# A change to a kernel

A Trainium2 kernel in raw Bass for eight cores. Each change is traced through the code before it is run; then its result is given, and at the end why.

## The inputs

From the reference program:

~~~python
D_MODEL = 2048
BATCH = 4
SEQ = 2048
DEPTH = 1
DEC_BATCH = 128
DEC_SEQ = 4
PAST_LEN = 16384
PAGE_SIZE = 128
MEM_LEN = 256
EPS = 1e-6
CONV_WIDTH = 3
D_CONV = D_MODEL // 2
D_GLA = D_MODEL - D_CONV
GLA_HEADS = 4
GLA_DV = D_GLA // GLA_HEADS
GLA_DK = GLA_DV // 2
GLA_RANK = 16
GLA_TAU = 16.0
GLA_CHUNK = 64
X_HEADS = 4
X_HD = D_MODEL // X_HEADS
D_FF = 5632
SIZES_IN = (D_CONV, D_CONV, D_CONV, GLA_HEADS * GLA_DK, GLA_HEADS * GLA_DK,
            GLA_HEADS * GLA_DV, GLA_HEADS * GLA_DV, GLA_RANK)
N_IN = sum(SIZES_IN)
kernel_name = "hymba_conv_gla_memxattn_convffn_step"
def setup_inputs(seed: int = 0) -> dict:
    key = jax.random.key(seed)
    ks = iter(jax.random.split(key, 40))
    def nrm(shape, scale):
        return jax.random.normal(next(ks), shape, jnp.float32) * scale
    def gain(shape):
        return 1.0 + nrm(shape, 0.02)
    L = DEPTH
    return {
        "x_prompt": nrm((BATCH, SEQ, D_MODEL), 1.0),
        "x_sample": nrm((DEC_BATCH, DEC_SEQ, D_MODEL), 1.0),
        "mem_prompt": nrm((BATCH, MEM_LEN, D_MODEL), 1.0),
        "cache_conv": nrm((L, DEC_BATCH, CONV_WIDTH - 1, D_CONV), 0.5),
        "state_gla": nrm((L, DEC_BATCH, GLA_HEADS, GLA_DK, GLA_DV), 0.3),
        "cache_ffn": nrm((L, DEC_BATCH, CONV_WIDTH - 1, D_FF), 1.0),
        "cache_mem_k": nrm((L, DEC_BATCH, MEM_LEN, X_HEADS, X_HD), 1.0),
        "cache_mem_v": nrm((L, DEC_BATCH, MEM_LEN, X_HEADS, X_HD), 1.0),
        "norm_mix": gain((L, D_MODEL)),
        "w_in": nrm((L, D_MODEL, N_IN), D_MODEL ** -0.5),
        "conv_w": nrm((L, CONV_WIDTH, D_CONV), CONV_WIDTH ** -0.5),
        "w_gate2": nrm((L, GLA_RANK, GLA_HEADS * GLA_DK), GLA_RANK ** -0.5),
        "b_gate": nrm((L, GLA_HEADS * GLA_DK), 0.1),
        "gla_norm": gain((L, D_GLA)),
        "w_out": nrm((L, D_MODEL, D_MODEL), D_MODEL ** -0.5),
        "norm_x": gain((L, D_MODEL)),
        "norm_mem": gain((L, D_MODEL)),
        "w_xq": nrm((L, D_MODEL, D_MODEL), D_MODEL ** -0.5),
        "w_xk": nrm((L, D_MODEL, D_MODEL), D_MODEL ** -0.5),
        "w_xv": nrm((L, D_MODEL, D_MODEL), D_MODEL ** -0.5),
        "w_xo": nrm((L, D_MODEL, D_MODEL), D_MODEL ** -0.5),
        "norm_ffn": gain((L, D_MODEL)),
        "w_ffn_gate": nrm((L, D_MODEL, D_FF), D_MODEL ** -0.5),
        "w_ffn_up": nrm((L, D_MODEL, D_FF), D_MODEL ** -0.5),
        "ffn_conv_w": nrm((L, CONV_WIDTH, D_FF), CONV_WIDTH ** -0.5),
        "ffn_conv_b": nrm((L, D_FF), 0.02),
        "w_ffn_down": nrm((L, D_FF, D_MODEL), D_FF ** -0.5),
        "norm_final": gain((D_MODEL,)),
    }
~~~

## The kernel

This version passes the check below. Parts that the changes do not touch are left out, as marked.

~~~python
import numpy as np
from contextlib import ExitStack
import concourse.bass as bass
import concourse.mybir as mybir
from concourse.bass_utils import run_bass_kernel_spmd
F32 = mybir.dt.float32
BF16 = mybir.dt.bfloat16
ALU = mybir.AluOpType
AF = mybir.ActivationFunctionType
AX = mybir.AxisListType
D = 2048
KC = 16
NT = 1092
NP = 1020
C3 = [(0, 364), (364, 728), (728, 1092)]
C3P = [(0, 340), (340, 680), (680, 1020)]
NSEQ = 16
DFF = 5632
FC = 44
EPS = 1e-6
QSC = 128 ** -0.5
XSC = 512 ** -0.5
TILES = [(0, 68)] + [(68 + 128 * i, 128) for i in range(8)]
TILESP = [(128 * i, min(128, NP - 128 * i)) for i in range(8)]
FG = [(0, 4), (4, 12), (12, 20), (20, 28), (28, 36), (36, 44)]
ESZ = {F32: 4, BF16: 2}
G8 = 8
NGR = 229376 // G8
UNIT = 2048
GI = dict(mix=0, x=1, mem=2, ffn=3, fin=4)
CF_AT = {}
CF_N = 0
# ... lines 33 to 35 left out
CB_N = 384 + NT
CLAST = [(0, 448), (448, 896), (896, 1092)]
class Sched:
    def __init__(self, nc, es):
# ... lines 40 to 42 left out
        self.sems = [es.enter_context(nc.semaphore('sem_' + k)) for k in ['pe', 'act', 'dve', 'pool']]
        self.pools = {'w': (4, 20), 's': (20, 52)}
        self.ns = 52
        self.sems += [es.enter_context(nc.semaphore('dsem%d' % i)) for i in range(4, self.ns)]
# ... lines 47 to 56 left out
        free = 1
# ... lines 58 to 82 left out
    def merged(self, aps):
        sp = sorted({s for a in aps if a is not None for s in self.spans(a)})
        out = []
        for l, h in sp:
            if out and l <= out[-1][1] and (l < NGR) == (out[-1][0] < NGR):
                out[-1][1] = max(out[-1][1], h)
            else:
                out.append([l, h])
        return out
    def wait(self, eng, s, v):
        if self.know[eng][s] >= v:
            return
        self.engs[eng].wait_ge(self.sems[s], int(v))
        self.know[eng][s] = v
        i = v // 16 - 1 if s >= 4 else v - 1
        np.maximum(self.know[eng], self.snap[s][i], out=self.know[eng])
# ... lines 99 to 114 left out
        def sn(s):
            v = need[s]
            return self.snap[s][v // 16 - 1 if s >= 4 else v - 1]
# ... lines 118 to 120 left out
    def commit(self, eng, s, v, rs, ws):
        self.snap[s].append(self.know[eng].copy())
        for l, h in ws:
            self.W[:, l:h] = 0
            self.R[:, l:h] = 0
            self.W[s, l:h] = v
        for l, h in rs:
            self.R[s, l:h] = v
    def op(self, eng, fn, r=(), w=()):
        rs, ws = self.merged(r), self.merged(w)
        self.sync(eng, rs, ws)
        s = self.src[eng]
        fn().then_inc(self.sems[s], 1)
        self.val[s] += 1
        self.commit(eng, s, int(self.val[s]), rs, ws)
    def mms(self, items):
        pe = self.nc.tensor
        def fn():
            last = None
            for (o, l, r, st, sp) in items:
                last = pe.matmul(o, lhsT=l, rhs=r, start=st, stop=sp, skip_group_check=True)
            return last
        self.op('pe', fn, r=[x[1] for x in items] + [x[2] for x in items], w=[x[0] for x in items])
    def trs(self, items):
        pe = self.nc.tensor
        def fn():
            last = None
            for (o, i, ident) in items:
                last = pe.transpose(out=o, in_=i, identity=ident)
            return last
        self.op('pe', fn, r=[x[1] for x in items] + [x[2] for x in items], w=[x[0] for x in items])
    def dma(self, eng, out, in_, dst=None, src=None):
        pool = 'w' if eng == 'pool' else 's'
        lo, hi = self.pools[pool]
# ... lines 155 to 163 left out
        self.commit(eng, s, int(self.val[s]), rs, ws)
    def load(self, eng, out, in_):
        self.dma(eng, out, in_, dst=out)
    def store(self, eng, out, in_):
        self.dma(eng, out, in_, src=in_)
    def finish(self):
        for s in range(self.ns):
            if self.val[s] > 0:
                self.wait('sp', s, int(self.val[s]))
class Ring:
    def __init__(self, S, ws, units):
        self.S = S
        self.ws = ws
        self.units = units
        self.q = []
        self.issued = 0
        self.used = 0
        self.head = 0
        self.live = {}
    def add(self, src, *shape):
        self.q.append((src, shape))
    def need(self, i):
        n = 1
        for x in self.q[i][1]:
            n *= x
        return n, -(-n // UNIT)
    def pump(self):
        while self.issued < len(self.q):
# ... lines 192 to 201 left out
            self.issued += 1
    def get(self):
        i = self.used
        self.used += 1
        assert i < self.issued, "no room for a slab"
        n, u = self.need(i)
        at = self.live[i][0]
        shape = self.q[i][1]
        flat = self.ws[:, at * UNIT:at * UNIT + n]
        names = ['a', 'b', 'c'][:len(shape)]
        if len(shape) == 1:
            return i, flat
        return i, flat.rearrange("p (%s) -> p %s" % (' '.join(names), ' '.join(names)), **dict(zip(names, shape)))
    def free(self, i):
        del self.live[i]
        self.pump()
def build():
    nc = bass.Bass("TRN2", target_bir_lowering=False)
    es = ExitStack()
    S = Sched(nc, es)
    pe, act, dve, pool, sp = nc.tensor, nc.scalar, nc.vector, nc.gpsimd, nc.sync
    def din(name, shape):
        return nc.dram_tensor(name, shape, F32, kind="ExternalInput").ap()
    def dout(name, shape):
        return nc.dram_tensor(name, shape, F32, kind="ExternalOutput").ap()
    x_all = din("x_all", [D, NT])
    x_pre = din("x_pre", [D, NP])
# ... lines 229 to 238 left out
    w_k = din("w_k", [4, 128, KC * 128])
    w_q = din("w_q", [4, 128, KC * 128])
    w_v = din("w_v", [4, 128, KC * 256])
# ... lines 242 to 254 left out
    o_mk = dout("o_mk", [D, 256])
    o_mv = dout("o_mv", [256, D])
    o_gla_s = dout("o_gla_s", [NSEQ, 128, 1024])
    B0 = (nc.sbuf_base + 63) // 64 * 64
    TOP = nc.sbuf_usable_end
    OFF = {}
    def at(name, shape, dt, off):
        n = ESZ[dt]
        for x in shape[1:]:
            n *= x
        assert off % 32 == 0 and off + n <= TOP, (name, off, n, TOP)
        t = nc.alloc_sbuf_tensor_at("s_" + name, shape, dt, offset=off)
        S.base[t.name] = ('sb', off)
        OFF[name] = off
        return t
    def r32(x):
        return (x + 31) // 32 * 32
    def stack(off, specs):
        out = {}
        for name, shape, dt in specs:
            out[name] = at(name, shape, dt, off)
            n = ESZ[dt]
            for x in shape[1:]:
                n *= x
            off = r32(off + n)
        return out, off
    def ps(name, shape, bank):
        t = es.enter_context(nc.psum_tensor(name, shape, F32))
        S.base[t.name] = ('ps', bank * 2048)
        return t
    P, off = stack(B0, [("identb", [128, 128], BF16), ("onesb", [128, 128], BF16), ("onesf", [128, 128], F32),
                        ("cf", [128, CF_N], F32), ("stat", [128, 64], F32)])
    RAo = r32(off)
    RBo = RAo + 34944
    RHo = RBo + 34944
    WSo = RHo + 69888
    Xo = WSo + 6 * 4096
    Eo = Xo + 8192
    Zo = Eo + 16384
    RA = at("RA", [128, KC, NT], BF16, RAo)
    RB = at("RB", [128, KC, NT], BF16, RBo)
    RH = at("RH", [128, KC, NT], F32, RHo)
    WS = at("ws", [128, 8 * UNIT], BF16, WSo)
    identb, onesb, onesf, cf, stat = P["identb"], P["onesb"], P["onesf"], P["cf"], P["stat"]
    ring = Ring(S, WS, 6)
    def cfv(name):
        a, n = CF_AT[name]
        return cf[:, a:a + n]
    gains = cfv("gains").rearrange("p (g c) -> p g c", g=5)
    convw = cfv("convw").rearrange("p (k c) -> p k c", k=3)
    fcw = cfv("fcw").rearrange("p (k c) -> p k c", k=3)
# ... lines 306 to 309 left out
    selm = cfv("selm")
    pa = ps("pa", [128, 3, 512], 0)
    pb = ps("pb", [128, 3, 512], 3)
    pc = ps("pc", [128, 512], 6)
    pd = ps("pd", [128, 512], 7)
    SETS = [pa, pb]
    pcb = pc[:].bitcast(BF16)
    pdb = pd[:].bitcast(BF16)
    def v3(pset, w=364, n=128):
        return pset[0:n, :, 0:w]
    def t3(t, c=3):
        return t.rearrange("p (c t) -> p c t", c=c)
    def A_(out, in_, func, scale=None, bias=None, accum=None, extra=()):
        kw = {}
        rd = [in_] + list(extra)
        if scale is not None:
            kw['scale'] = scale
            if not isinstance(scale, float):
                rd.append(scale)
        if bias is not None:
            kw['bias'] = bias
            if not isinstance(bias, float):
                rd.append(bias)
        wr = [out]
        if accum is not None:
            kw['accum_out'] = accum
            wr.append(accum)
        S.op('act', lambda: act.activation(out=out, in_=in_, func=func, **kw), r=rd, w=wr)
    def AC(out, in_):
        S.op('act', lambda: act.copy(out=out, in_=in_), r=[in_], w=[out])
    def TT(out, a, b, op, eng='dve'):
        e = dve if eng == 'dve' else pool
        S.op(eng, lambda: e.tensor_tensor(out=out, in0=a, in1=b, op=op), r=[a, b], w=[out])
    def TS(out, a, s1, op0, s2=None, op1=None, eng='dve'):
        e = dve if eng == 'dve' else pool
        rd = [a] + [x for x in (s1, s2) if x is not None and not isinstance(x, float)]
        kw = dict(scalar1=s1, scalar2=s2, op0=op0)
        if op1 is not None:
            kw['op1'] = op1
        S.op(eng, lambda: e.tensor_scalar(out=out, in0=a, **kw), r=rd, w=[out])
    def STT(out, a, s, b, op0, op1):
        rd = [a, b] + ([] if isinstance(s, float) else [s])
        S.op('dve', lambda: dve.scalar_tensor_tensor(out=out, in0=a, scalar=s, in1=b, op0=op0, op1=op1), r=rd, w=[out])
    def RCP(out, a):
        S.op('dve', lambda: dve.reciprocal(out=out, in_=a), r=[a], w=[out])
    MUL, ADD = ALU.mult, ALU.add
    def unit(pset, wl, xT, ncol=128, nk=KC, order='c', chunks=C3, ks=None):
        ks = list(range(nk)) if ks is None else ks
        if order == 'c':
            for ci, (a, b) in enumerate(chunks):
                S.mms([(pset[0:ncol, ci, 0:b - a], wl(k), xT(k)[:, a:b], k == ks[0], k == ks[-1]) for k in ks])
        else:
            for k in ks:
                unit_k(pset, wl, xT, k, k == ks[0], k == ks[-1], ncol, chunks)
    def unit_k(pset, wl, xT, k, first, last, ncol=128, chunks=C3):
        S.mms([(pset[0:ncol, ci, 0:b - a], wl(k), xT(k)[:, a:b], first, last) for ci, (a, b) in enumerate(chunks)])
    def xa(k):
        return RA[:, k, :]
    def stats(acc, chunks, banks, ln_out, rs_out, rs2_out=None):
        for ci, (a, b) in enumerate(chunks):
            bk = banks[ci % len(banks)]
            S.mms([(bk[:, 0:b - a], onesf[:, :], acc[:, a:b], True, True)])
            A_(ln_out[:, a:b], bk[:, 0:b - a], AF.Ln, scale=1.0 / D, bias=EPS)
        n = chunks[-1][1]
        if rs2_out is not None:
            A_(rs_out[:, 0:n], ln_out[:, 0:n], AF.Exp, scale=-0.5)
            A_(rs2_out[:, 0:n], ln_out[:, 0:n], AF.Exp, scale=-1.0)
        else:
            A_(rs_out[:, 0:n], ln_out[:, 0:n], AF.Exp, scale=-0.5)
    Z, zoff = stack(Zo, [("maskC", [128, 128], BF16), ("mask0", [128, 128], BF16), ("smask", [128, NT], BF16),
                         ("wg2", [16, 512], BF16), ("g1T", [16, NT], BF16), ("g1Tp", [16, NP], BF16),
                         ("expL", [128, 4, 25], F32), ("Sst", [128, 4, 256], F32), ("Sbb", [128, 2, 1024], BF16),
                         ("rcol", [128, 32], F32), ("pcc", [128, 8, 32], F32), ("utl", [128, 8, 34], F32),
                         ("memz", [128, 3, 256], BF16), ("wg1", [128, KC, 16], BF16)])
    maskC, mask0, smask, wg2, g1T, g1Tp = Z["maskC"], Z["mask0"], Z["smask"], Z["wg2"], Z["g1T"], Z["g1Tp"]
    expL, Sst, Sbb_t, rcol, pcc, utl, memz = Z["expL"], Z["Sst"], Z["Sbb"], Z["rcol"], Z["pcc"], Z["utl"], Z["memz"]
    Sbb = [Sbb_t[:, i, :].rearrange("p (h v) -> p h v", h=4) for i in range(2)]
    qt = at("qt", [128, 4, NT], BF16, RHo)
    kt = at("kt", [128, 4, NT], BF16, RHo + 8736)
    vt = at("vt", [128, 9, 1024], BF16, RHo + 17472)
    rstd = at("rstd", [128, NT], F32, RHo + 35904)
    rstd2 = at("rstd2", [128, NT], F32, RHo + 40288)
    R2 = RHo + 44672
    scr = [at("scr%d" % i, [128, NT], F32, R2 + 4384 * i) for i in range(4)]
    rstdp = at("rstdp", [128, NP], F32, R2 + 17536)
    khTp = at("khTp", [128, NP], BF16, R2 + 21632)
    rstdm = at("rstdm", [128, 256], F32, R2 + 23680)
    memt_t = at("memt", [128, 1, 256], BF16, R2 + 24704)
    khp = at("khp", [128, 8, 128], BF16, Xo)
    vp = at("vp", [128, 8, 256], BF16, Xo + 2048)
    ostg = at("ostg", [128, 2, 256], F32, Xo + 6144)
    mema = at("mema", [128, 8, 256], BF16, RHo + 40288)
    memb = at("memb", [128, 4, 256], BF16, RBo + 32640)
    memT = [mema[:, k, :] for k in range(8)] + [memb[:, k, :] for k in range(4)] + [memz[:, k, :] for k in range(3)] + [memt_t[:, 0, :]]
    mkT = at("mkT", [128, KC, 256], BF16, Eo)
    mvb = at("mvb", [128, 2, D], BF16, Eo + 8192)
    xTp = at("xTp", [128, KC, NP], BF16, RBo)
    stg = [at("stg%d" % i, [128, 2, NT], F32, RHo + 8736 * i) for i in range(4)]
    sqs = [at("sqs%d" % i, [128, 2, NT], F32, R2 + 8736 * i) for i in range(2)]
    acc0 = at("acc0", [128, NT], F32, R2 + 17536)
    lnb = at("lnb", [128, NT], F32, RHo + 40288)
    stgp = [at("stgp%d" % i, [128, NP], F32, Eo + 4096 * i) for i in range(4)]
    sqp = [at("sqp%d" % i, [128, NP], F32, Xo + 4096 * i) for i in range(2)]
    memst = at("memst", [128, KC, 256], F32, Eo)
    memsq = at("memsq", [128, 4, 256], F32, Xo)
    with nc.allow_non_contiguous_dma(reason="small constant loads"):
        S.load('sp', cf[:, :], cf_d)
        S.load('pool', identb[:, :], cb_d[:, 0:128])
        S.load('pool', wg2[:, :], wg2_d)
        S.load('pool', maskC[:, :], cb_d[:, 128:256])
        S.load('pool', mask0[:, :], cb_d[:, 256:384])
        S.load('pool', smask[:, :], cb_d[:, 384:384 + NT])
    S.load('pool', Z['wg1'][:, :, :], w_g1.rearrange('p (k n) -> p k n', k=KC))
    S.op('dve', lambda: dve.memset(onesb[:, :], 1.0), w=[onesb[:, :]])
    S.op('dve', lambda: dve.memset(onesf[:, :], 1.0), w=[onesf[:, :]])
    TS(negb, negb, -1.0, MUL)
    wg1 = Z["wg1"]
    NMEM = [3, 3, 3, 3]
    mem_src = [(w_xk, c) for c in range(8)] + [(w_xv, c) for c in range(8)]
    mi = 0
    for h in range(4):
        ring.add(w_k[h], KC, 128)
        ring.add(w_q[h], KC, 128)
        ring.add(w_v[h], KC, 256)
        for _ in range(NMEM[h]):
            ring.add(mem_src[mi][0][mem_src[mi][1]], KC, 256)
            mi += 1
    for j in range(4):
        ring.add(mem_src[mi][0][mem_src[mi][1]], KC, 256)
        ring.add(w_r[j], KC, 256)
        mi += 1
    for j in range(8):
        ring.add(w_conv[j], 3, KC, 128)
    for j in range(8):
        ring.add(w_out[j], KC, 256)
    for j in range(2):
        ring.add(w_xq[j], KC, 256)
    CORD = [list('KKFKKFVVVV')] * 3 + [list('KFKFKFKFVVVV')]
    for h in range(4):
        cnt = dict(K=0, V=0, F=0)
        for o in CORD[h]:
            n = cnt[o]
            cnt[o] += 1
            if o == 'K':
                ring.add(cmk_d[h, n], 16, 256)
            elif o == 'V':
                ring.add(cmv_d[h, n], 8, 512)
            elif h < 3:
                ring.add(w_xq[2 * (h + 1) + n], KC, 256)
            else:
                ring.add(w_xo[0, n], 8, 512)
    for q4 in range(4):
        ring.add(w_xo[1, q4], 8, 512)
    di = 0
    for gi, (f0, f1) in enumerate(FG):
        ng = f1 - f0
        if gi == 0:
            ring.add(w_fgu[f0], 2, KC, 128)
        for c in range(f0 + 1, f1):
            ring.add(w_fgu[c], 2, KC, 128)
        if gi + 1 < len(FG):
            ring.add(w_fgu[f1], 2, KC, 128)
        for q in range(ng // 2):
            ring.add(w_fd[di], ng, 4096 // ng)
            di += 1
    ring.pump()
    x_r = x_all.rearrange("(k p) t -> p k t", p=128)
    for p in range(8):
        st = stg[p % 4]
        sq = sqs[p % 2]
        S.load('sp', st[:, :, :], x_r[:, 2 * p:2 * p + 2, :])
        A_(sq[:, :, :], st[:, :, :], AF.Square)
        A_(RA[:, 2 * p, :], st[:, 0, :], AF.Copy, scale=gains[:, 0, 2 * p:2 * p + 1])
        TS(RA[:, 2 * p + 1, :], st[:, 1, :], gains[:, 0, 2 * p + 1:2 * p + 2], MUL)
        if p == 0:
            TT(acc0[:, :], sq[:, 0, :], sq[:, 1, :], ADD)
        else:
            TT(acc0[:, :], acc0[:, :], sq[:, 0, :], ADD)
            TT(acc0[:, :], acc0[:, :], sq[:, 1, :], ADD)
    ik, wk = ring.get()
    for k in range(KC):
        unit_k(pa, lambda kk: wg1[:, kk, :], xa, k, k == 0, k == KC - 1, ncol=16)
        unit_k(pb, lambda kk: wk[:, kk, :], xa, k, k == 0, k == KC - 1)
    stats(acc0, C3, [pc, pd], lnb, rstd)
    def rcols(row, tiles, c0):
        S.mms([(pd[0:n, i:i + 1], row[0:1, a:a + n], onesf[0:1, 0:1], True, True) for i, (a, n) in enumerate(tiles)])
        for i, (a, n) in enumerate(tiles):
            if n < 128:
                AC(rcol[0:n, c0 + i:c0 + i + 1], pd[0:n, i:i + 1])
        full = [i for i, (a, n) in enumerate(tiles) if n == 128]
        AC(rcol[:, c0 + full[0]:c0 + full[-1] + 1], pd[:, full[0]:full[-1] + 1])
    rcols(rstd, TILES, 0)
    TT(t3(g1T[:, :]), v3(pa, 364, 16), t3(rstd[0:16, :]), MUL)
    def gate(h, gT, chunks, dst, n):
        for ci, (a, b) in enumerate(chunks):
            bank = (pc, pd)[ci % 2]
            S.mms([(bank[:, 0:b - a], wg2[:, h * 128:(h + 1) * 128], gT[:, a:b], True, True)])
            A_(dst[:, a:b], bank[:, 0:b - a], AF.Exp, scale=-1.0, bias=negb[:, h:h + 1])
        A_(dst[:, 0:n], dst[:, 0:n], AF.Ln, scale=1.0, bias=1.0)
    def scan(dst, m, src):
        S.op('dve', lambda: dve.tensor_tensor_scan(out=dst, data0=m, data1=src, initial=0.0, op0=MUL, op1=ADD),
             r=[m, src], w=[dst])
    def gate_main(h):
        gate(h, g1T, C3, scr[0], NT)
        scan(scr[0][:, :], smask[:, :], scr[0][:, :])
        for (e0, c, st_, n) in ((0, 195, 128, 8), (8, 67, 1, 1), (9, 3, 4, 16)):
            A_(expL[:, h, e0:e0 + n], scr[0][:, c:c + st_ * (n - 1) + 1:st_], AF.Exp, scale=-1.0 / 16)
        A_(scr[1][:, :], scr[0][:, :], AF.Exp, scale=1.0 / 16)
        TT(scr[1][:, :], scr[1][:, :], rstd[:, :], MUL)
        A_(scr[2][:, :], scr[0][:, :], AF.Exp, scale=-1.0 / 16)
        TT(scr[2][:, :], scr[2][:, :], rstd[:, :], MUL)
    def gate_pre(h):
        gate(h, g1Tp, C3P, scr[3], NP)
        scan(scr[3][:, 0:NP], onesf[:, 0:1].broadcast_to([128, NP]), scr[3][:, 0:NP])
        nb = stat[:, 0:1]
        TS(nb, scr[3][:, NP - 1:NP], -1.0 / 16, MUL)
        A_(scr[3][:, 0:NP], scr[3][:, 0:NP], AF.Exp, scale=1.0 / 16, bias=nb)
        TT(scr[3][:, 0:NP], scr[3][:, 0:NP], rstdp[:, :], MUL)
    vb = [0]
    def v_tiles(wv, xT, tiles, c0, out):
        for p in range(0, len(tiles), 2):
            bank = (pc, pd)[vb[0] % 2]
            vb[0] += 1
            for i, (a, n) in enumerate(tiles[p:p + 2]):
                S.mms([(bank[0:n, i * 256:(i + 1) * 256], xT[:, k, a:a + n], wv[:, k, :], k == 0, k == KC - 1) for k in range(KC)])
            for i, (a, n) in enumerate(tiles[p:p + 2]):
                A_(out(p + i)[0:n], bank[0:n, i * 256:(i + 1) * 256], AF.Copy, scale=rcol[0:n, c0 + p + i:c0 + p + i + 1])
    mem_n = [0]
    mb = [0]
    def mem_slab():
        c = mem_n[0]
        mem_n[0] += 1
        i, w = ring.get()
        for j in range(2):
            bank = (pc, pd)[mb[0] % 2]
            so = mb[0] % 2
            mb[0] += 1
            if c < 8:
                blk = 2 * c + j
                S.mms([(bank[:, 0:256], w[:, k, j * 128:(j + 1) * 128], memT[k], k == 0, k == KC - 1) for k in range(KC)])
                TT(ostg[:, so, :], bank[:, 0:256], rstdm[:, :], MUL)
                AC(mkT[:, blk, :], ostg[:, so, :])
                S.store('sp', o_mk[blk * 128:(blk + 1) * 128, :], ostg[:, so, :])
            else:
                cc = c - 8
                S.mms([(bank[:, 0:256], memT[k][:, j * 128:(j + 1) * 128], w[:, k, :], k == 0, k == KC - 1) for k in range(KC)])
                A_(ostg[:, so, :], bank[:, 0:256], AF.Copy, scale=rcol[:, 20 + j:21 + j])
                AC(mvb[:, j, cc * 256:(cc + 1) * 256], ostg[:, so, :])
                S.store('sp', o_mv[j * 128:(j + 1) * 128, cc * 256:(cc + 1) * 256], ostg[:, so, :])
        ring.free(i)
    def xpa(k):
        return xTp[:, k, :]
    gate_main(0)
    TT(t3(kt[:, 0, :]), v3(pb), t3(scr[1][:, :]), MUL)
    iq, wq_ = ring.get()
    unit(pa, lambda k: wq_[:, k, :], xa)
    STT(t3(qt[:, 0, :]), v3(pa), QSC, t3(scr[2][:, :]), MUL, MUL)
    ring.free(iq)
    iv, wv_ = ring.get()
    v_tiles(wv_, RA, TILES, 0, lambda t: vt[:, t, 0:256])
    for k in range(KC):
        sb_ = stgp[k % 4]
        sq = sqp[k % 2]
        S.load('sp', sb_[:, :], x_pre[k * 128:(k + 1) * 128, :])
        A_(sq[:, :], sb_[:, :], AF.Square)
        if k % 2 == 0:
            A_(xTp[:, k, :], sb_[:, :], AF.Copy, scale=gains[:, 0, k:k + 1])
        else:
            TS(xTp[:, k, :], sb_[:, :], gains[:, 0, k:k + 1], MUL)
        if k == 0:
            TS(acc0[:, 0:NP], sq[:, :], 1.0, MUL)
        else:
            TT(acc0[:, 0:NP], acc0[:, 0:NP], sq[:, :], ADD)
        unit_k(pa, lambda kk: wg1[:, kk, :], xpa, k, k == 0, k == KC - 1, 16, C3P)
        unit_k(pb, lambda kk: wk[:, kk, :], xpa, k, k == 0, k == KC - 1, 128, C3P)
    ring.free(ik)
    stats(acc0, C3P, [pc, pd], rstdp, rstdp)
    rcols(rstdp, TILESP, 9)
    TT(t3(g1Tp[:, :]), v3(pa, 340, 16), t3(rstdp[0:16, :]), MUL)
    S.load('sp', memst[:, :, :], mem.rearrange("p (k m) -> p k m", k=KC))
    gate_pre(0)
    TT(t3(khTp[:, :]), v3(pb, 340), t3(scr[3][:, 0:NP]), MUL)
    for q in range(4):
        A_(memsq[:, :, :], memst[:, 4 * q:4 * q + 4, :], AF.Square)
        for k in range(4):
            if q == 0 and k == 0:
                TS(rstdm[:, :], memsq[:, 0, :], 1.0, MUL)
            else:
                TT(rstdm[:, :], rstdm[:, :], memsq[:, k, :], ADD)
    for k in range(KC):
        if k % 2:
            TS(memT[k], memst[:, k, :], gains[:, 2, k:k + 1], MUL)
        else:
            A_(memT[k], memst[:, k, :], AF.Copy, scale=gains[:, 2, k:k + 1])
    S.mms([(pc[:, 0:256], onesf[:, :], rstdm[:, :], True, True)])
    A_(rstdm[:, :], pc[:, 0:256], AF.Ln, scale=1.0 / D, bias=EPS)
    A_(rstdm[:, :], rstdm[:, :], AF.Exp, scale=-0.5)
    S.mms([(pd[:, j:j + 1], rstdm[0:1, j * 128:(j + 1) * 128], onesf[0:1, 0:1], True, True) for j in range(2)])
    AC(rcol[:, 20:22], pd[:, 0:2])
    for h in range(4):
        if h > 0:
            ik, wk = ring.get()
            unit(pa, lambda k: wk[:, k, :], xa)
            TT(t3(kt[:, h, :]), v3(pa), t3(scr[1][:, :]), MUL)
            unit(pb, lambda k: wk[:, k, :], xpa, chunks=C3P)
            TT(t3(khTp[:, :]), v3(pb, 340), t3(scr[3][:, 0:NP]), MUL)
            ring.free(ik)
            iq, wq_ = ring.get()
            unit(pa, lambda k: wq_[:, k, :], xa)
            STT(t3(qt[:, h, :]), v3(pa), QSC, t3(scr[2][:, :]), MUL, MUL)
            ring.free(iq)
            iv, wv_ = ring.get()
            v_tiles(wv_, RA, TILES, 0, lambda t: vt[:, t, h * 256:(h + 1) * 256])
        if h < 3:
            gate_main(h + 1)
        v_tiles(wv_, xTp, TILESP, 9, lambda t: vp[:, t, :])
        ring.free(iv)
        if h < 3:
            gate_pre(h + 1)
        S.trs([(pcb[0:n, t * 128:(t + 1) * 128], khTp[:, a:a + n], identb[:, :]) for t, (a, n) in enumerate(TILESP)])
        AC(khp[:, 0:7, :], pcb[:, 0:896].rearrange("p (t d) -> p t d", t=7))
        AC(khp[0:124, 7, :], pcb[0:124, 896:1024])
        mem_slab()
        S.mms([(pd[:, 0:256], khp[0:n, t, :], vp[0:n, t, :], t == 0, t == 7) for t, (a, n) in enumerate(TILESP)])
        AC(Sbb[0][:, h, :], pd[:, 0:256])
        AC(Sst[:, h, :], pd[:, 0:256])
        for _ in range(NMEM[h] - 1):
            mem_slab()
    rn = 0
    for j2 in range(4):
        mem_slab()
        i, w = ring.get()
        for j in range(2):
            jj = 2 * j2 + j
            pset = SETS[rn % 2]
            t_ = scr[rn % 2]
            rn += 1
            unit(pset, lambda k: w[:, k, j * 128:(j + 1) * 128], xa)
            TT(t3(t_[:, :]), v3(pset), t3(rstd[:, :]), MUL)
            A_(t_[:, :], t_[:, :], AF.Silu)
            TS(RB[:, 8 + jj, :], t_[:, :], glan[:, jj:jj + 1], MUL)
        ring.free(i)
    A_(rstd2[:, :], rstd[:, :], AF.Square)
    Bt, boff = stack(R2, [("t1", [128, NT], F32), ("t2", [128, NT], F32), ("t3", [128, NT], F32),
                          ("osb", [128, 1024], F32), ("sqb", [128, 1024], BF16), ("rstdg", [128, 512], F32),
                          ("khT", [128, 4, 128], BF16), ("khat", [128, 4, 128], BF16), ("Am", [128, 4, 128], BF16)])
    assert boff <= RHo + 69888
    Bs, boff = stack(OFF["smask"], [("sbs0", [128, 4, 256], BF16), ("sbs1", [128, 4, 256], BF16),
                                            ("khm0", [128, 4, 128], BF16), ("khm1", [128, 4, 128], BF16)])
    assert boff <= OFF["expL"]
    s0b = [at("s0b%d" % i, [128, 4, 256], F32, Xo + 4096 * i) for i in range(2)]
    t1, t2, t3b, osb, sqb, rstdg = Bt["t1"], Bt["t2"], Bt["t3"], Bt["osb"], Bt["sqb"], Bt["rstdg"]
    khT, khat, Am = Bt["khT"], Bt["khat"], Bt["Am"]
    sbs = [Bs["sbs0"], Bs["sbs1"]]
    khm = [Bs["khm0"], Bs["khm1"]]
    S.load('sp', pcc[:, :, :], cconv_d.rearrange("p (j r) -> p j r", j=8))
    def taps(cc, u, w3, c, p3):
        y3 = cc[:, 0:64].rearrange("p (s t) -> p s t", s=16)
        u3 = u[:, 0:64].rearrange("p (s t) -> p s t", s=16)
        for (tap, sh) in ((1, 1), (0, 2)):
            wc = w3[:, tap, c:c + 1]
            STT(cc[:, 64 + sh:NT], u[:, 64:NT - sh], wc, cc[:, 64 + sh:NT], MUL, ADD)
            STT(y3[:, :, sh:4], u3[:, :, 0:4 - sh], wc, y3[:, :, sh:4], MUL, ADD)
        STT(y3[:, :, 0:1], p3[:, :, 1:2], w3[:, 1, c:c + 1], y3[:, :, 0:1], MUL, ADD)
        STT(y3[:, :, 0:2], p3[:, :, 0:2], w3[:, 0, c:c + 1], y3[:, :, 0:2], MUL, ADD)
    def tails(dst, u):
        AC(dst[:, 0:32].rearrange("p (s r) -> p s r", s=16), u[:, 0:64].rearrange("p (s t) -> p s t", s=16)[:, :, 2:4])
        AC(dst[:, 32:34], u[:, NT - 2:NT])
    def conv_gen():
        for jj in range(8):
            i, w = ring.get()
            for u in range(3):
                for ci, (a, b) in enumerate(C3):
                    bank = pa[:, ci, 0:b - a]
                    S.mms([(bank, w[:, u, k, :], RA[:, k, a:b], k == 0, k == KC - 1) for k in range(KC)])
                    if u == 0:
                        TT(t1[:, a:b], bank, rstd2[:, a:b], MUL)
                    elif u == 1:
                        TT(t3b[:, a:b], bank, rstd[:, a:b], MUL)
                    else:
                        TT(t1[:, a:b], bank, t1[:, a:b], MUL)
                    if u == 2 and ci == 2:
                        ring.free(i)
                        tails(utl[:, jj, :], t1)
                        A_(t2[:, :], t1[:, :], AF.Copy, scale=convw[:, 2, jj:jj + 1])
                        taps(t2, t1, convw, jj, pcc[:, jj, :].rearrange("p (s r) -> p s r", s=16))
                        TT(RB[:, jj, :], t2[:, :], t3b[:, :], MUL, eng='pool')
                    yield
    cg_it = conv_gen()
    def fill(n):
        for _ in range(n):
            next(cg_it, None)
    def post(c0, n, evac):
        o3 = osb[:, 0:8 * n].rearrange("p (b t) -> p b t", b=8)
        o4 = osb[:, 0:8 * n].rearrange("p (h c t) -> p h c t", h=4, c=2)
        A_(sqb[:, 0:8 * n], osb[:, 0:8 * n] if evac else pb[:, 0:2, :].rearrange("p b t -> p (b t)"), AF.Square)
        def part2():
            S.mms([(pc[:, h * n:(h + 1) * n], onesb[:, :], sqb[:, (h * 2 + vc) * n:(h * 2 + vc + 1) * n], vc == 0, vc == 1)
                   for h in range(4) for vc in range(2)])
            A_(rstdg[:, 0:4 * n], pc[:, 0:4 * n], AF.Ln, scale=1.0 / 256, bias=EPS)
            A_(rstdg[:, 0:4 * n], rstdg[:, 0:4 * n], AF.Exp, scale=-0.5)
            r4 = rstdg[:, 0:4 * n].rearrange("p (h t) -> p h t", h=4).unsqueeze(2).broadcast_to([128, 4, 2, n])
            src = o4 if evac else pb[:, 0:2, :].rearrange("p b (h c t) -> p (b h) c t", h=2, c=2)
            TT(o4, src, r4, MUL)
            TT(RB[:, 8:16, c0:c0 + n], o3, RB[:, 8:16, c0:c0 + n], MUL)
        return part2
    def AT(c0, n, mask):
        S.mms([(pc[0:n, h * n:(h + 1) * n], kt[:, h, c0:c0 + n], qt[:, h, c0:c0 + n], True, True) for h in range(4)])
        TT(Am[0:n, :, 0:n], pc[0:n, 0:4 * n].rearrange("p (h t) -> p h t", h=4),
           mask[0:n, 0:n].unsqueeze(1).broadcast_to([n, 4, n]), MUL)
    def khat_T(n):
        S.trs([(pdb[0:n, h * 128:(h + 1) * 128], khT[:, h, 0:n], identb[:, :]) for h in range(4)])
        AC(khat[0:n, :, :], pdb[0:n, 0:512].rearrange("p (h d) -> p h d", h=4))
    DS = [pb[:, 2, 0:256], pb[:, 2, 256:512], pd[:, 0:256], pd[:, 256:512]]
    def ds_mm(kh, n, t):
        S.mms([(DS[h], kh[0:n, h, :], vt[0:n, t, h * 256:(h + 1) * 256], True, True) for h in range(4)])
    def st_upd(dst, e):
        for h in range(4):
            STT(dst[:, h, :], dst[:, h, :], expL[:, h, e:e + 1], DS[h], MUL, ADD)
    def s0_load(q_):
        S.load('sp', s0b[q_ % 2][:, :, :], sgla_d[q_].rearrange("p (h v) -> p h v", h=4))
    s0_load(0)
    s0_load(1)
    AT(0, 68, mask0)
    for h in range(4):
        TT(khT[:, h, 0:64].rearrange("p (s t) -> p s t", s=16), kt[:, h, 0:64].rearrange("p (s t) -> p s t", s=16),
           expL[:, h, 9:25].unsqueeze(2).broadcast_to([128, 16, 4]), MUL)
        TS(khT[:, h, 64:68], kt[:, h, 64:68], expL[:, h, 8:9], MUL)
    khat_T(68)
    fill(2)
    for b_ in range(8):
        h, vc = b_ // 2, b_ % 2
        S.mms([(pb[:, b_ // 4, (b_ % 4) * 68:(b_ % 4 + 1) * 68], vt[0:68, 0, b_ * 128:(b_ + 1) * 128], Am[0:68, h, 0:68], True, True),
               (pb[:, b_ // 4, 272 + (b_ % 4) * 4:276 + (b_ % 4) * 4], Sbb[0][:, h, vc * 128:(vc + 1) * 128], qt[:, h, 64:68], True, True)])
    for s_ in range(NSEQ):
        s2 = s_ % 2
        AC(sbs[s2][:, :, :], s0b[s2][:, :, :])
        TS(khm[s2][0:68, :, :], khat[0:68, :, :], selm[0:68, s_:s_ + 1], MUL)
        S.mms([(pc[:, b_ * 64 + 4 * s_:b_ * 64 + 4 * s_ + 4], sbs[s2][:, b_ // 2, (b_ % 2) * 128:(b_ % 2 + 1) * 128],
                qt[:, b_ // 2, 4 * s_:4 * s_ + 4], True, True) for b_ in range(8)])
        ds_mm(khm[s2], 68, 0)
        st_upd(s0b[s2], 9 + s_)
        S.store('sp', o_gla_s[s_].rearrange("p (h v) -> p h v", h=4), s0b[s2][:, :, :])
        if s_ + 2 < NSEQ:
            s0_load(s_ + 2)
        fill(1 + s_ % 2)
    TS(khm[0][0:68, :, :], khat[0:68, :, :], selm[0:68, 16:17], MUL)
    ds_mm(khm[0], 68, 0)
    st_upd(Sst, 8)
    AC(Sbb[1], Sst[:, :, :])
    o68 = osb[:, 0:544].rearrange("p (b t) -> p b t", b=8)
    AC(o68[:, :, 0:64], pc[:, :].rearrange("p (b t) -> p b t", b=8))
    for g in range(2):
        AC(o68[:, 4 * g:4 * g + 4, 64:68], pb[:, g, 272:288].rearrange("p (b t) -> p b t", b=4))
        TT(o68[:, 4 * g:4 * g + 4, :], pb[:, g, 0:272].rearrange("p (b t) -> p b t", b=4), o68[:, 4 * g:4 * g + 4, :], ADD)
    fill(2)
    p2 = post(0, 68, True)
    ring.units = 8
    ring.pump()
    cur = 1
    for ci in range(1, 9):
        c0 = 68 + 128 * (ci - 1)
        for h in range(4):
            TS(khT[:, h, :], kt[:, h, c0:c0 + 128], expL[:, h, ci - 1:ci], MUL)
        fill(1)
        p2()
# ... lines 776 to 802 left out
    def pset_next():
        un[0] += 1
        return SETS[un[0] % 2]
    def resid(dm, pset, gi, sq, acc, rstart):
        TT(t3(RH[:, dm, :]), v3(pset), t3(RH[:, dm, :]), ADD)
        if gi is None:
            return
        A_(RA[:, dm, :], RH[:, dm, :], AF.Copy, scale=gains[:, gi, dm:dm + 1])
        A_(sq[:, :], RH[:, dm, :], AF.Square)
        if rstart:
            TS(acc[:, :], sq[:, :], 1.0, MUL)
        else:
            TT(acc[:, :], acc[:, :], sq[:, :], ADD, eng='pool')
    for dm in range(KC):
        S.load('sp', RH[:, dm, :], x_r[:, dm, :])
    KO = list(range(8, 16)) + list(range(8))
    for j2 in range(8):
# ... lines 820 to 825 left out
        ring.free(i)
    def q_unit(w, j, blk, pset, order='c'):
        unit(pset, lambda k: w[:, k, j * 128:(j + 1) * 128], xa, order=order)
        STT(t3(RB[:, blk, :]), v3(pset), XSC, t3(rstdx[:, :]), MUL, MUL)
# ... lines 830 to 844 left out
    def pbank():
        pbk[0] += 1
        return pbk[0] % 3
    def softmax(src, n, m, slot, c0):
        mx = stat[0:n, c0:c0 + m]
        sm = stat[0:n, c0 + 2:c0 + 2 + m]
        S.op('dve', lambda: dve.tensor_reduce(out=mx, in_=src, op=ALU.max, axis=AX.X, negate=True), r=[src], w=[mx])
        for i in range(m):
            A_(Pt[0:n, slot, i * 256:(i + 1) * 256], src[:, i, :], AF.Exp, scale=1.0, bias=stat[0:n, c0 + i:c0 + i + 1],
               accum=stat[0:n, c0 + 2 + i:c0 + 3 + i])
        RCP(sm, sm)
        for i in range(m):
            TS(Pt[0:n, slot, i * 256:(i + 1) * 256], Pt[0:n, slot, i * 256:(i + 1) * 256], stat[0:n, c0 + 2 + i:c0 + 3 + i], MUL)
    def wo_unit(w, p, dm, j, pset, gi=None, order='c'):
        unit(pset, lambda k: w[:, k, j * 128:(j + 1) * 128], lambda k: RB[:, 8 * p + k, :], nk=8, order=order)
        resid(dm, pset, gi, sqf, accf, dm == 0)
# ... lines 861 to 891 left out
            def tr():
                S.trs([(pcb[:, (mc * 2 + i) * 128:(mc * 2 + i + 1) * 128],
                        Pt[:, tp % 2, i * 256 + mc * 128:i * 256 + (mc + 1) * 128], identb[:, :])
                       for mc in range(2) for i in range(2)])
                a = 68 + 256 * tp
                AC(PT[:, :, a:a + 256], pcb[:, 0:512].rearrange("p (c t) -> p c t", c=2))
            return tr
        def kgroup(sg):
            i, w = ring.get()
            for s4 in range(4):
                s_ = 4 * sg + s4
                S.mms([(pd[0:68, 0:256], qpad[:, dc, 68 * s_:68 * s_ + 68], w[:, s4 * 4 + dc, :], s_ == 0 and dc == 0, False)
                       for dc in range(4)])
            ring.free(i)
# ... lines 906 to 968 left out
    cc = at("cc", [128, NT], F32, Eo + 8768)
    ub = at("ub", [128, NT], F32, Eo)
    def aslot(fc):
        return RB[:, fc % 16, :]
    def down(gi):
        f0, f1 = FG[gi]
        ng = f1 - f0
        nb = 32 // ng
        for q in range(ng // 2):
            i, w = ring.get()
            for j in range(nb):
                dm = q * nb + j
                pset = pset_next()
                unit(pset, lambda k: w[:, k, j * 128:(j + 1) * 128], lambda k: aslot(f0 + k), nk=ng)
                TT(t3(RH[:, dm, :]), v3(pset), t3(RH[:, dm, :]), ADD)
            ring.free(i)
# ... lines 985 to 1022 left out
    BANKS = [(pa, 0), (pb, 0), (pa, 1), (pb, 1), (pa, 2), (pb, 2)]
# ... lines 1024 to 1046 left out
    for i, _ in sl:
# ... lines 1048 to 1054 left out
    def put(name, v):
        a, n = CF_AT[name]
        cf[:, a:a + n] = np.asarray(v, np.float32).reshape(128, n)
# ... lines 1058 to 1080 left out
def fm_slabs(w, cw):
    k, n = w.shape[0] // 128, w.shape[1] // cw
    return w.reshape(k, 128, n, cw).transpose(2, 1, 0, 3).reshape(n, 128, k * cw)
_W_CACHE = {}
# ... lines 1085 to 1112 left out
    x_pre = np.zeros((NP, D), np.float32)
# ... lines 1114 to 1132 left out
_NC_CACHE = {}
def kernel(**inputs):
# ... lines 1135 to 1141 left out
    R = res.results
# ... lines 1143 to 1173 left out
~~~

## The check

Each version is built for the chip and then run in the instruction-level simulator with its race detector on. The run must end, and the outputs must be finite and agree with the reference within bounds. A version can fail by a data race, a semaphore race, a deadlock, NaN or inf, wrong values, a read of memory that it has not written, or a refusal by the build. The simulator fills memory that was never written with NaN and refuses most reads of bytes that still belong to an earlier tile.

## Change 1, to the kernel above

~~~diff
--- before.py
+++ after.py
@@ -411,7 +411,7 @@
     stgp = [at("stgp%d" % i, [128, NP], F32, Eo + 4096 * i) for i in range(4)]
     sqp = [at("sqp%d" % i, [128, NP], F32, Xo + 4096 * i) for i in range(2)]
     memst = at("memst", [128, KC, 256], F32, Eo)
-    memsq = at("memsq", [128, 4, 256], F32, Xo)
+    memsq = at("memsq", [128, 4, 256], F32, RHo + 40288)
     with nc.allow_non_contiguous_dma(reason="small constant loads"):
         S.load('sp', cf[:, :], cf_d)
         S.load('pool', identb[:, :], cb_d[:, 0:128])
@@ -424,20 +424,27 @@
     S.op('dve', lambda: dve.memset(onesf[:, :], 1.0), w=[onesf[:, :]])
     TS(negb, negb, -1.0, MUL)
     wg1 = Z["wg1"]
-    NMEM = [3, 3, 3, 3]
     mem_src = [(w_xk, c) for c in range(8)] + [(w_xv, c) for c in range(8)]
-    mi = 0
-    for h in range(4):
+    mem_src = [w_[c] for w_, c in mem_src]
+    def add_mem(n):
+        for _ in range(n):
+            ring.add(mem_src.pop(0), KC, 256)
+    ring.add(w_k[0], KC, 128)
+    ring.add(w_q[0], KC, 128)
+    ring.add(w_v[0], KC, 256)
+    ring.add(w_k[1], KC, 128)
+    ring.add(w_q[1], KC, 128)
+    add_mem(2)
+    ring.add(w_v[1], KC, 256)
+    add_mem(4)
+    for h in (2, 3):
         ring.add(w_k[h], KC, 128)
+        add_mem(1)
         ring.add(w_q[h], KC, 128)
         ring.add(w_v[h], KC, 256)
-        for _ in range(NMEM[h]):
-            ring.add(mem_src[mi][0][mem_src[mi][1]], KC, 256)
-            mi += 1
+        add_mem(4)
     for j in range(4):
-        ring.add(mem_src[mi][0][mem_src[mi][1]], KC, 256)
         ring.add(w_r[j], KC, 256)
-        mi += 1
     for j in range(8):
         ring.add(w_conv[j], 3, KC, 128)
     for j in range(8):
@@ -535,60 +542,98 @@
             for i, (a, n) in enumerate(tiles[p:p + 2]):
                 A_(out(p + i)[0:n], bank[0:n, i * 256:(i + 1) * 256], AF.Copy, scale=rcol[0:n, c0 + p + i:c0 + p + i + 1])
     mem_n = [0]
-    mb = [0]
-    def mem_slab():
-        c = mem_n[0]
+    mem_cur = [None]
+    def mem_block():
+        n = mem_n[0]
         mem_n[0] += 1
-        i, w = ring.get()
-        for j in range(2):
-            bank = (pc, pd)[mb[0] % 2]
-            so = mb[0] % 2
-            mb[0] += 1
-            if c < 8:
-                blk = 2 * c + j
-                S.mms([(bank[:, 0:256], w[:, k, j * 128:(j + 1) * 128], memT[k], k == 0, k == KC - 1) for k in range(KC)])
-                TT(ostg[:, so, :], bank[:, 0:256], rstdm[:, :], MUL)
-                AC(mkT[:, blk, :], ostg[:, so, :])
-                S.store('sp', o_mk[blk * 128:(blk + 1) * 128, :], ostg[:, so, :])
-            else:
-                cc = c - 8
-                S.mms([(bank[:, 0:256], memT[k][:, j * 128:(j + 1) * 128], w[:, k, :], k == 0, k == KC - 1) for k in range(KC)])
-                A_(ostg[:, so, :], bank[:, 0:256], AF.Copy, scale=rcol[:, 20 + j:21 + j])
-                AC(mvb[:, j, cc * 256:(cc + 1) * 256], ostg[:, so, :])
-                S.store('sp', o_mv[j * 128:(j + 1) * 128, cc * 256:(cc + 1) * 256], ostg[:, so, :])
-        ring.free(i)
+        c, j = n // 2, n % 2
+        if j == 0:
+            mem_cur[0] = ring.get()
+        i, w = mem_cur[0]
+        bank = (pc, pd)[n % 2]
+        so = n % 2
+        if c < 8:
+            S.mms([(bank[:, 0:256], w[:, k, j * 128:(j + 1) * 128], memT[k], k == 0, k == KC - 1) for k in range(KC)])
+            TT(ostg[:, so, :], bank[:, 0:256], rstdm[:, :], MUL)
+            AC(mkT[:, n, :], ostg[:, so, :])
+            S.store('sp', o_mk[n * 128:(n + 1) * 128, :], ostg[:, so, :])
+        else:
+            cc = c - 8
+            S.mms([(bank[:, 0:256], memT[k][:, j * 128:(j + 1) * 128], w[:, k, :], k == 0, k == KC - 1) for k in range(KC)])
+            A_(ostg[:, so, :], bank[:, 0:256], AF.Copy, scale=rcol[:, 20 + j:21 + j])
+            TS(mvb[:, j, cc * 256:(cc + 1) * 256], bank[:, 0:256], rcol[:, 20 + j:21 + j], MUL)
+            S.store('sp', o_mv[j * 128:(j + 1) * 128, cc * 256:(cc + 1) * 256], ostg[:, so, :])
+        if j == 1:
+            ring.free(i)
     def xpa(k):
         return xTp[:, k, :]
+    pre_k = [0]
+    def pre_chunks(n):
+        for _ in range(n):
+            k = pre_k[0]
+            if k == KC:
+                return
+            pre_k[0] += 1
+            sb_ = stgp[k % 4]
+            sq = sqp[k % 2]
+            S.load('sp', sb_[:, :], x_pre[k * 128:(k + 1) * 128, :])
+            A_(sq[:, :], sb_[:, :], AF.Square)
+            TS(xTp[:, k, :], sb_[:, :], gains[:, 0, k:k + 1], MUL)
+            if k == 0:
+                TS(acc0[:, 0:NP], sq[:, :], 1.0, MUL, eng='pool')
+            else:
+                TT(acc0[:, 0:NP], acc0[:, 0:NP], sq[:, :], ADD, eng='pool')
+    def k_main(h, w, done=False):
+        if not done:
+            unit(pa, lambda k: w[:, k, :], xa)
+        TT(t3(kt[:, h, :]), v3(pb if done else pa), t3(scr[1][:, :]), MUL)
+    def q_main(h):
+        i, w = ring.get()
+        unit(pa, lambda k: w[:, k, :], xa)
+        STT(t3(qt[:, h, :]), v3(pa), QSC, t3(scr[2][:, :]), MUL, MUL)
+        ring.free(i)
+    def k_pre(w):
+        unit(pb, lambda k: w[:, k, :], xpa, chunks=C3P)
+        TT(t3(khTp[:, :]), v3(pb, 340), t3(scr[3][:, 0:NP]), MUL)
+    def v_main(h, w, a=0, b=9):
+        v_tiles(w, RA, TILES[a:b], a, lambda t: vt[:, a + t, h * 256:(h + 1) * 256])
+    def kh_T():
+        S.trs([(pcb[0:n, t * 128:(t + 1) * 128], khTp[:, a:a + n], identb[:, :]) for t, (a, n) in enumerate(TILESP)])
+        AC(khp[:, 0:7, :], pcb[:, 0:896].rearrange("p (t d) -> p t d", t=7))
+        AC(khp[0:124, 7, :], pcb[0:124, 896:1024])
+    def S_pre(h):
+        S.mms([(pd[:, 0:256], khp[0:n, t, :], vp[0:n, t, :], t == 0, t == 7) for t, (a, n) in enumerate(TILESP)])
+        AC(Sbb[0][:, h, :], pd[:, 0:256])
+        AC(Sst[:, h, :], pd[:, 0:256])
+    pre_chunks(4)
     gate_main(0)
-    TT(t3(kt[:, 0, :]), v3(pb), t3(scr[1][:, :]), MUL)
-    iq, wq_ = ring.get()
-    unit(pa, lambda k: wq_[:, k, :], xa)
-    STT(t3(qt[:, 0, :]), v3(pa), QSC, t3(scr[2][:, :]), MUL, MUL)
-    ring.free(iq)
-    iv, wv_ = ring.get()
-    v_tiles(wv_, RA, TILES, 0, lambda t: vt[:, t, 0:256])
-    for k in range(KC):
-        sb_ = stgp[k % 4]
-        sq = sqp[k % 2]
-        S.load('sp', sb_[:, :], x_pre[k * 128:(k + 1) * 128, :])
-        A_(sq[:, :], sb_[:, :], AF.Square)
-        if k % 2 == 0:
-            A_(xTp[:, k, :], sb_[:, :], AF.Copy, scale=gains[:, 0, k:k + 1])
-        else:
-            TS(xTp[:, k, :], sb_[:, :], gains[:, 0, k:k + 1], MUL)
-        if k == 0:
-            TS(acc0[:, 0:NP], sq[:, :], 1.0, MUL)
-        else:
-            TT(acc0[:, 0:NP], acc0[:, 0:NP], sq[:, :], ADD)
-        unit_k(pa, lambda kk: wg1[:, kk, :], xpa, k, k == 0, k == KC - 1, 16, C3P)
-        unit_k(pb, lambda kk: wk[:, kk, :], xpa, k, k == 0, k == KC - 1, 128, C3P)
-    ring.free(ik)
+    k_main(0, None, True)
+    q_main(0)
+    iv0, wv0 = ring.get()
+    pre_chunks(2)
+    v_main(0, wv0, 0, 4)
+    pre_chunks(3)
+    gate_main(1)
+    v_main(0, wv0, 4, 8)
+    pre_chunks(4)
+    v_main(0, wv0, 8, 9)
+    ik1, wk1 = ring.get()
+    k_main(1, wk1)
+    pre_chunks(3)
+    q_main(1)
     stats(acc0, C3P, [pc, pd], rstdp, rstdp)
     rcols(rstdp, TILESP, 9)
-    TT(t3(g1Tp[:, :]), v3(pa, 340, 16), t3(rstdp[0:16, :]), MUL)
     S.load('sp', memst[:, :, :], mem.rearrange("p (k m) -> p k m", k=KC))
+    unit(pb, lambda k: wg1[:, k, :], xpa, 16, chunks=C3P)
+    TT(t3(g1Tp[:, :]), v3(pb, 340, 16), t3(rstdp[0:16, :]), MUL)
+    unit(pb, lambda k: wk[:, k, :], xpa, chunks=C3P)
+    ring.free(ik)
     gate_pre(0)
     TT(t3(khTp[:, :]), v3(pb, 340), t3(scr[3][:, 0:NP]), MUL)
+    v_tiles(wv0, xTp, TILESP, 9, lambda t: vp[:, t, :])
+    ring.free(iv0)
+    kh_T()
+    gate_pre(1)
     for q in range(4):
         A_(memsq[:, :, :], memst[:, 4 * q:4 * q + 4, :], AF.Square)
         for k in range(4):
@@ -601,43 +646,51 @@
             TS(memT[k], memst[:, k, :], gains[:, 2, k:k + 1], MUL)
         else:
             A_(memT[k], memst[:, k, :], AF.Copy, scale=gains[:, 2, k:k + 1])
+    k_pre(wk1)
+    ring.free(ik1)
+    S_pre(0)
     S.mms([(pc[:, 0:256], onesf[:, :], rstdm[:, :], True, True)])
     A_(rstdm[:, :], pc[:, 0:256], AF.Ln, scale=1.0 / D, bias=EPS)
     A_(rstdm[:, :], rstdm[:, :], AF.Exp, scale=-0.5)
     S.mms([(pd[:, j:j + 1], rstdm[0:1, j * 128:(j + 1) * 128], onesf[0:1, 0:1], True, True) for j in range(2)])
     AC(rcol[:, 20:22], pd[:, 0:2])
-    for h in range(4):
-        if h > 0:
-            ik, wk = ring.get()
-            unit(pa, lambda k: wk[:, k, :], xa)
-            TT(t3(kt[:, h, :]), v3(pa), t3(scr[1][:, :]), MUL)
-            unit(pb, lambda k: wk[:, k, :], xpa, chunks=C3P)
-            TT(t3(khTp[:, :]), v3(pb, 340), t3(scr[3][:, 0:NP]), MUL)
-            ring.free(ik)
-            iq, wq_ = ring.get()
-            unit(pa, lambda k: wq_[:, k, :], xa)
-            STT(t3(qt[:, h, :]), v3(pa), QSC, t3(scr[2][:, :]), MUL, MUL)
-            ring.free(iq)
-            iv, wv_ = ring.get()
-            v_tiles(wv_, RA, TILES, 0, lambda t: vt[:, t, h * 256:(h + 1) * 256])
+    kh_T()
+    gate_main(2)
+    for _ in range(4):
+        mem_block()
+    iv, wv_ = ring.get()
+    v_main(1, wv_)
+    gate_pre(2)
+    v_tiles(wv_, xTp, TILESP, 9, lambda t: vp[:, t, :])
+    ring.free(iv)
+    mem_block()
+    S_pre(1)
+    for _ in range(7):
+        mem_block()
+    for h in (2, 3):
+        ik, wk = ring.get()
+        k_main(h, wk)
+        k_pre(wk)
+        ring.free(ik)
+        mem_block()
+        kh_T()
+        q_main(h)
+        mem_block()
+        iv, wv_ = ring.get()
         if h < 3:
             gate_main(h + 1)
+        v_main(h, wv_)
+        if h < 3:
+            gate_pre(h + 1)
         v_tiles(wv_, xTp, TILESP, 9, lambda t: vp[:, t, :])
         ring.free(iv)
-        if h < 3:
-            gate_pre(h + 1)
-        S.trs([(pcb[0:n, t * 128:(t + 1) * 128], khTp[:, a:a + n], identb[:, :]) for t, (a, n) in enumerate(TILESP)])
-        AC(khp[:, 0:7, :], pcb[:, 0:896].rearrange("p (t d) -> p t d", t=7))
-        AC(khp[0:124, 7, :], pcb[0:124, 896:1024])
-        mem_slab()
-        S.mms([(pd[:, 0:256], khp[0:n, t, :], vp[0:n, t, :], t == 0, t == 7) for t, (a, n) in enumerate(TILESP)])
-        AC(Sbb[0][:, h, :], pd[:, 0:256])
-        AC(Sst[:, h, :], pd[:, 0:256])
-        for _ in range(NMEM[h] - 1):
-            mem_slab()
+        mem_block()
+        S_pre(h)
+        for _ in range(7):
+            mem_block()
+    assert mem_n[0] == 32
     rn = 0
     for j2 in range(4):
-        mem_slab()
         i, w = ring.get()
         for j in range(2):
             jj = 2 * j2 + j
~~~

### Trace

1. Hunks in order.
- `memsq` moves from `Xo` to `RHo + 40288`.
- The ring queue is reordered: k0, q0, v0, k1, q1, two mem, v1, four mem; then for h = 2, 3: k, one mem, q, v, four mem; then four `w_r`.
- `mem_slab` becomes `mem_block`, half a slab per call. Banks are pc/pd and `ostg` slots 0/1 by `n % 2`. The V half now writes `mvb` by a Vector `TS` straight from the bank.
- `pre_chunks` splits the x_pre pass. Its sum `acc0` goes to the pool engine and its scaling all to Vector.
- Helpers `k_main`, `q_main`, `k_pre`, `v_main`, `kh_T` and `S_pre` are added and the head 0 and 1 work is interleaved. The g1Tp and k0 prefix products become whole `unit` calls on pb.
- The h loop covers 2 and 3 only, and the `w_r` loop loses its `mem_slab()`.

2. Does the ring queue match the gets? The gets run: wk0 (earlier), `q_main(0)` q0, `iv0` v0, `ik1` k1, `q_main(1)` q1. Four mem blocks then take 2 slabs, `iv` takes v1, and 1 + 7 blocks take 4 slabs. For h = 2: k2; a block with n = 12, even, takes one slab; `q_main` takes q2; block n = 13 finishes the slab; v2; 1 + 7 blocks take 4 slabs. For h = 3, n starts at 22, also even, with the same pattern. Totals are 4 + 8 + 10 + 10 = 32 blocks, which the assert wants, and 2 + 4 + 5 + 5 = 16 slabs. Order and shapes agree.

3. Is there room at each get? The body of `pump` is left out; the arithmetic is for 6 units. k0 is 1 unit, q0 1, v0 2, k1 1 and q1 1, together exactly 6, so all five can be issued before any free. q0 and q1 are freed, then k0 (`ring.free(ik)`), which gives units 0 and 1 to mem0. `ring.free(iv0)` gives 2 and 3 to mem1, and `ring.free(ik1)` gives 4 and 5 to v1. All of this precedes the first `mem_block`. For h = 2, k2 could sit at 2, mem6 at 3-4, q2 at 5 and v2 at 0-1. For h = 3, k3 could sit at 4, mem11 at 0-1 after a wrap, q3 at 2, and v3 at 3-4 once k3 is freed, which happens before `q_main(3)`. No get needs more than is free. The three-unit `w_conv` slabs fit as 0-2 and 3-5. The wrap rule itself is unseen.

4. Do the `pre_chunks` counts cover all of x_pre before the sum is used? 4 + 2 + 3 + 4 + 3 = 16 = KC, all before `stats(acc0, C3P, ...)`. k = 0 starts `acc0` by `TS ... eng='pool'`, and k = 15 ends it. Main `stats` read `acc0` earlier, so the pool write follows that read in the tracker. Operands are fp32 in SBUF and touch no PSUM, so they are legal for the pool engine. Each Q7 core owns its own partitions in both the read and the write, so the in-place chain crosses no core.

5. Addresses of this phase. `acc0[:, 0:NP]` spans R2+17536 to 21616, and `khTp` begins at R2+21632. `sqp` uses Xo to Xo+8176, and `khp`, `vp` and `ostg` are first written after the last chunk. `stgp` fills Eo to 16384, and `memst` is loaded there after all sixteen chunks have been traced. `xTp` ends at RBo+32640, where `memb` starts. Spans use `S.base`, so aliases are compared by real address.

6. Is `memsq` safe at RHo+40288? It is 4 × 256 × 4 = 4096 bytes, ending at 44384, before scr at R2 = 44672. `lnb` there was read only by the main stats. `mema` covers the same 4096 bytes, but its writes `memT[k]` come after all four `q` trips have read `memsq`, with tracked WAR. `rstd2` is written only after the `w_r` loop, when no `memT` read remains. The move is needed, because `vp` and `khp` for head 0 are now live at Xo; it closes that conflict.

7. Do the gate values survive reordering? `gate_main(0)` gives scr1/scr2, used by `k_main(0)` and `q_main(0)`; then `gate_main(1)` serves `k_main(1)` and `q_main(1)`. `gate_main(2)` is traced after both. Inside h = 2, `gate_main(3)` follows `q_main(2)`. For scr3: `gate_pre(0)`, the khTp product, `gate_pre(1)`, `k_pre(wk1)`, `gate_pre(2)`, `k_pre` for h = 2, `gate_pre(3)`. g1Tp is written before `gate_pre(0)`. Every use meets its own head.

8. PSUM values held across steps. `k_main(0, None, True)` reads pb; only `pre_chunks(4)` and `gate_main(0)` lie before it, and they use no pb. Next pb holds the 16-row wg1 product, read by `v3(pb, 340, 16)`, then the wk product. `gate_pre(0)` uses pc/pd only, so that product survives to the `khTp` TT. `unit(..., 16, ...)` passes ncol = 16.

9. khp and vp. Head 0: `v_tiles` writes vp, `kh_T` writes khp, `k_pre(wk1)` rewrites khTp only, `S_pre(0)` reads, and then `kh_T()` serves head 1. vp for head 1 comes after `S_pre(0)` and before `S_pre(1)`. In h = 2, 3 the order is khTp, `kh_T`, vp, `S_pre(h)`. The last tile is 124 rows in both write and read.

10. Does `v_main` index correctly? For (4, 8) it passes c0 = 4, so rcol column 4 + t pairs with `vt[:, 4 + t]`; for (8, 9) it is one tile, column 8. The tiles 0..8 are each written once. `rcols(rstdp, TILESP, 9)` fills columns 9 to 16, and columns 20 and 21 come from rstdm before the first V block.

11. Mem blocks. n = 0 uses pc and slot 0; n = 15 is K block 15 on pd; n = 16 is V with c = 8, j = 0; n = 31 gives cc = 7, j = 1. mkT and mvb overlie `memst`, whose last read is the `memT` loop, traced before. Slot reuse of `ostg` two blocks later meets the store's tracked read.

12. The V block has `A_(ostg[...], bank...)` on ScalarE and then `TS(mvb[...], bank[:, 0:256], ...)` on Vector. Both read the same bank, and no data edge links them; formerly `AC(mvb, ostg)` read SBUF. The Trainium skill's PSUM page says that ScalarE and VectorE reads of one bank and quadrant at once also collide. Whether they are ordered rests on `sync` and `spans`, which are left out. `commit` does keep R per source for PSUM spans, and `merged` keeps PSUM apart from SBUF, so the information for such an order exists, but no printed line shows its use. This stays open. The next matmul into the bank is a write over tracked reads of both engines. Values are right: the fp32 product times rcol, rounded to bf16.

13. Weighing. Queue order, space, aliases, gates and indices all close. The riskiest new access is the Vector read of `bank` beside the ScalarE read. No printed line closes it or shows it unordered, and a bank conflict there would be the first fault. The other risky move, `memsq` over `mema`, is closed by the order of the `for q` loop before the `memT` writes. The forecast is a pass, with the bank conflict as the main doubt.

Verdict before the run: it passes the check (chance of passing: 72 in 100).

### Result

The version passed the check.

## Why change 1 passed

A near version read memory that it had not written, or went out of bounds:

~~~text
RuntimeError: Attempt to read data for sbuf tensor s_khp_79 (id: 42) accessed memory that's potentially conflicting with
  - s_memsq_102 (line 266, 
~~~

From that version to this one:

~~~diff
--- before.py
+++ after.py
@@ -412,5 +412,5 @@
     sqp = [at("sqp%d" % i, [128, NP], F32, Xo + 4096 * i) for i in range(2)]
     memst = at("memst", [128, KC, 256], F32, Eo)
-    memsq = at("memsq", [128, 4, 256], F32, Xo)
+    memsq = at("memsq", [128, 4, 256], F32, RHo + 40288)
     with nc.allow_non_contiguous_dma(reason="small constant loads"):
         S.load('sp', cf[:, :], cf_d)
~~~

The weak place is the four `for q in range(4)` writes of `memsq`. The change moves head 0's `v_tiles(wv0, ...)` and `kh_T()` before them, and `S_pre(0)` reads `khp` and `vp` after them. With `memsq` at `Xo`, its 4 × 256 × 4 = 4096 bytes cover all 2048 bytes of `khp` and the first 2048 of `vp`.

The near version differs only in that offset, and its message names a read of `s_khp` conflicting with `s_memsq`. The reader is likely `S_pre(0)`: in the printed lines only `S_pre` reads `khp`, and `kh_T()` rewrites it before each later head's call.

`memsq = at(..., RHo + 40288)` prevents it. That range ends at RHo + 44384, before `scr` at RHo + 44672. `lnb` there is no longer read, `rstd2` comes after the `w_r` loop, and `mema` (also 4096 bytes) is written only by the `memT[k]` loop, after the last `memsq` read.

The rule comes from the message: bytes still to be read must not be overwritten under another name. The code's offsets and order meet it.

The trace in hindsight. The forecast was right. Step 6 decided it: it found `vp` and `khp` live at `Xo` and closed the new range.

Step 5, "`stgp` fills Eo to 16384": the last slot starts at 12288 and holds 4080 bytes, so it ends at 16368. Step 8, "only `pre_chunks(4)` and `gate_main(0)` lie before it": main `stats`, `rcols` and the `g1T` product also lie between; they use pc, pd and pa, so pb still survives.

Steps 3 and 12 rested on left-out lines (`pump`, `sync`, `spans`). The run settles that no get lacked room and that the simulator reported no conflict for the two reads of `bank`. What orders those reads stays unprinted, and the chip was not run.

To carry over. When work is interleaved so that a buffer's write now precedes, and its read follows, a scratch step, compare the byte ranges of all names at that offset, and check the scratch's new home for its last read before the next name's first write.
